# A change to a kernel

A Trainium2 kernel in raw Bass. Each change is traced through the code before it is run; then its result is given, and at the end why.

## The inputs

From the reference program:

~~~python
D_MODEL = 2048
BATCH = 1
SEQ = 256
DEPTH = 1
CHUNK = 64
LEFT_CHUNKS = 8
BAND = LEFT_CHUNKS + 1
MIX_WIDTH = D_MODEL
ATTN_WIDTH = MIX_WIDTH // 2
POOL_WIDTH = MIX_WIDTH - ATTN_WIDTH
HEAD_DIM = 128
N_HEADS = ATTN_WIDTH // HEAD_DIM
REL_CLIP = 128
POOL_WINDOWS = (2, 4, 8, 16)
N_POOL_GROUPS = len(POOL_WINDOWS)
POOL_GROUP = POOL_WIDTH // N_POOL_GROUPS
IN_WIDTH = 3 * ATTN_WIDTH + POOL_WIDTH
D_FF = 5632
CONV_WIDTH = 3
NORM_EPS = 1e-6
DEPTH_2 = 2
Q_BLOCK = 128
N_A = DEPTH_2 // 2
N_B = DEPTH_2 - N_A
RWKV_HEAD = 64
RWKV_HEADS = D_MODEL // RWKV_HEAD
DECAY_LORA = max(32, int(round(1.8 * D_MODEL ** 0.5 / 32)) * 32)
AAA_LORA = max(32, int(round(1.8 * D_MODEL ** 0.5 / 32)) * 32)
GN_EPS = 64e-5
DIFF_HEADS = D_MODEL // 256
DIFF_HEAD_DIM = D_MODEL // DIFF_HEADS // 2
SUBLN_EPS = 1e-5
DEEPNORM_ALPHA = (2.0 * DEPTH_2) ** 0.25
DEEPNORM_BETA = (8.0 * DEPTH_2) ** -0.25
LN_EPS = 1e-5
_drawn_inputs = setup_inputs
def setup_inputs(seed=0):
    out = dict(first_inputs(seed))
    for name, value in second_inputs(seed + 1).items():
        if name != "x":
            out[name + "_2"] = value
    return out
def setup_inputs(seed=0):
    import zlib
    import numpy as np
    out = dict(_drawn_inputs(seed))
    spreads = {}
    factors = {'pre_mix_g': 2.82,
     'rel_bias': 3.571,
     'pool_scale': 2.963,
     'post_mix_g': 2.988,
     'pre_ffn_g': 3.003,
     'conv_b': 5.853,
     'post_ffn_g': 4.209,
     'a_w1_2': 60.31,
     'a_w2_2': 58.872,
     'a_k_k_2': 200.0,
     'a_k_a_2': 4.022,
     'a_gn_g_2': 50.032,
     'a_gn_b_2': 200.0,
     'b_subln_g_2': 8.0,
     'ln_b_2': 3.824}
    for name, (base, spread) in spreads.items():
        noise = np.random.default_rng([zlib.crc32(name.encode()), seed]).standard_normal(out[name].shape)
        drawn = base * np.exp(spread * noise) if base else spread * noise
        out[name] = __import__('jax').numpy.asarray(drawn.astype(out[name].dtype))
    for name, factor in factors.items():
        out[name] = (out[name] * factor).astype(out[name].dtype)
    return out
~~~

## The kernel

This version passes the check below. Parts that the changes do not touch are left out, as marked.

~~~python
import math
from contextlib import ExitStack
import numpy as np
import concourse.bass as bass
from concourse import mybir
F32 = mybir.dt.float32
F32R = mybir.dt.float32r
ALU = mybir.AluOpType
ACT = mybir.ActivationFunctionType
AX = mybir.AxisListType
ds = bass.ds
P = 128
T = 256
D = 2048
KD = D // P
FF = 5632
KF = FF // P
HALF = D // 2
HT = HALF // P
CHUNK = 64
NCH = T // CHUNK
# ... lines 22 to 30 left out
LORA = 96
# ... lines 32 to 37 left out
COL = {}
# ... lines 39 to 43 left out
CONSTS = [("ident", P), ("ones", P), ("headones", P), ("stack", CHUNK), ("quarter", CHUNK), ("headsel", CHUNK), ("pairsel", CHUNK), ("flip", P),
          ("band", 2 * T), ("dist", 2 * T), ("invcount", 4 * T), ("scan", T), ("tri", 2 * 2 * CHUNK), ("expand", D)]
CCOL = {}
# ... lines 47 to 51 left out
def constants():
    c = np.zeros((P, N_CONST), np.float32)
    def put(name, a):
        c[:, CCOL[name]:CCOL[name] + a.shape[1]] = a
    p = np.arange(P)[:, None]
    t = np.arange(T)[None]
    put("ident", np.eye(P))
# ... lines 59 to 65 stand in the diff
    put("flip", np.eye(P)[::-1])
    q = [p, p + P]
    seen = [(t // CHUNK) <= (x // CHUNK) for x in q]
    put("band", np.concatenate([np.where(s, 0.0, NEG) for s in seen], 1))
    put("dist", np.concatenate([np.where(s, np.abs(x - t), -100 * NEG) for s, x in zip(seen, q)], 1))
    put("invcount", np.concatenate([np.repeat(1.0 / np.minimum(t + 1, w), P, 0) for w in POOL_WINDOWS], 1))
    put("scan", np.repeat((t % CHUNK != 0), P, 0))
    h, s = p // 64, p % 64
    col = np.arange(2 * CHUNK)[None]
    same = (col // 64) == h
    tc = col[:, :64]
    put("tri", np.concatenate([same & (col % 64 > s), tc > s, tc >= s], 1))
    return c
KU = 4
UNIT_COLS = 256
RAW = 8
SPL = 4
class Counts:
    def __init__(self, eng):
        self.eng, self.n, self.reg = eng, {}, None
    def __call__(self, sem, k=1, what=""):
# ... lines 87 to 92 left out
    def total(self, sem, what=""):
        return self.n[(sem.name, what)]
    def loop(self, iters, per):
        return _Loop(self, iters, {(s.name, "") if not isinstance(s, tuple) else (s[0].name, s[1]): k for s, k in per.items()})
# ... lines 97 to 115 left out
def program(nc, h):
    root = ExitStack()
    sems = {}
    def sem(name):
        sems[name] = root.enter_context(nc.semaphore(name))
        return sems[name]
    def sb(scope, name, shape, dt=F32):
        return scope.enter_context(nc.sbuf_tensor(name, shape, dt))
    def dram(name, shape):
        return nc.dram_tensor(name, shape, F32, kind="Internal").ap()
    with root:
# ... lines 127 to 129 left out
        IDENT, ONES, HEADONES = (CF[:, CCOL[n]:CCOL[n] + P] for n in ("ident", "ones", "headones"))
        TRI2 = CF[:, NFIX:NFIX + P]
        TRI_S = CF[:, NFIX + P:NFIX + P + CHUNK]
        TRI_I = CF[:, NFIX + P + CHUNK:]
        QUARTER = CF[:, CCOL["quarter"]:CCOL["quarter"] + CHUNK]
# ... lines 135 to 137 left out
        RAWW = sb(root, "raw_w", [P, RAW, KU, UNIT_COLS])
# ... lines 139 to 148 left out
        with ExitStack() as s1:
            B1, B1H, B1L = operand_buffer(s1, "mix")
            Z = sb(s1, "z", [P, 2 * KD, T])
# ... lines 152 to 157 left out
            with ExitStack() as s2:
                VTOK = sb(s2, "v_tok", [P, 8, 2, P])
                POOLW = sb(s2, "pool_w", [P, 4, 2, 2 * P])
                PA = sb(s2, "pool_a", [P, HT, T])
                PB = sb(s2, "pool_b", [P, HT, T])
                HANK = sb(s2, "bias_hankel", [P, 8, 384])
                FLIP = sb(s2, "flip", [P, P])
                BAND = sb(s2, "band", [P, 2, T])
                INVC = sb(s2, "invcount", [P, 4, T])
                SS = sb(s2, "scores", [P, 2, 2, T])
                PT = sb(s2, "probs_t", [P, 2, 384])
                ST = sb(s2, "softmax_stats", [P, 2, 4])
        with ExitStack() as s1:
# ... lines 171 to 175 left out
            CV = sb(s1, "conv", [P, 4, T])
            GE = sb(s1, "gate", [P, 2, T])
            HG = sb(s1, "gated", [P, 2, T])
        with ExitStack() as s1:
            K, V = (sb(s1, n, [P, KD, T]) for n in ("k", "v"))
            with ExitStack() as s2:
                RK = sb(s2, "r_kappa", [P, 2, KD, T])
                R, KAP = RK[:, 0, :, :], RK[:, 1, :, :]
# ... lines 184 to 192 left out
            with ExitStack() as s2:
                sb(s2, "place_of_r_kappa", [P, 2, KD, T])
                BET, BON = (sb(s2, n, [P, KD, T]) for n in ("beta", "bonus"))
                with ExitStack() as s3:
# ... lines 197 to 205 stand in the diff
                    GNT = sb(s3, "group_norm_temps", [P, 2, 4, T])
                    EXP4 = sb(s3, "head_expand", [32, D])
                    RS4 = sb(s3, "head_rstd", [32, 2, T])
# ... lines 209 to 213 left out
        with ExitStack() as s1:
            A5, A5H, A5L = operand_buffer(s1, "x_split")
            KS5, VS5, Q5, G5 = (sb(s1, n, [P, KD, T]) for n in ("k_shared", "v_shared", "q_diff", "silu_g_diff"))
            DIST = sb(s1, "distance", [P, 2, T])
# ... lines 218 to 220 left out
            LAM = sb(s1, "lambda", [P, 4])
            OSQ = sb(s1, "o_squares", [P, 2, 2, T])
# ... lines 223 to 232 left out
        BANKS = root.enter_context(nc.psum_tensor("acc", [P, 4, 2 * T], F32))
        ACC = [BANKS[:, i, :] for i in range(4)]
        AUX = [root.enter_context(nc.psum_tensor(f"aux{i}", [P, 512], F32)) for i in range(4)]
# ... lines 236 to 253 left out
        dstep, gstep = sem("dve_step"), sem("pool_step")
# ... lines 255 to 270 left out
        kk_norm, kk_ready, kk_wide = sem("kk_norm"), sem("kk_ready"), sem("kk_wide")
        exp_in, exp4_in = sem("expand_loaded"), sem("expand_loaded_again")
# ... lines 273 to 290 stand in the diff
        gn_sq_sum, gn_var, gn_rstd = sem("gn_sq_sum"), sem("gn_var"), sem("gn_rstd")
        gn_wide = sem("gn_rstd_wide")
# ... lines 293 to 309 left out
        STREAMS = [(3, A3H, A3L, V, A3), (0, B3H, B3L, R, B3), (1, A3H, A3L, K, A3), (2, B3H, B3L, V, B3)]
        W1S = RAWW[:, 0:3, :, :].rearrange("p a b c -> p (a b c)").rearrange("p (w k n) -> p w k n", w=2, k=KD)
        SCAN = tmp(30)
        FLAT = RAWW[:, :, :, :].rearrange("p a b c -> p (a b c)")
        EXP3 = FLAT[0:32, 22 * T:30 * T]
        H = CHUNK // 2
        def decay(f):
            return FLAT[:, (16 + 2 * (f % 2)) * T:][:, 0:NCH * (CHUNK + 1)].rearrange("p (c t) -> p c t", c=NCH)
        def by_chunk(x):
            return x.rearrange("p (c t) -> p c t", c=NCH)
# ... lines 320 to 337 stand in the diff
            def weights(iters, at, ku=KU, kt0=0, k0=0):
                with seen.loop(iters, {lo_made: RAW}) as i:
                    for b in range(2):
                        w, col = at(i, b)
                        wk = w.rearrange("(k p) n -> p k n", p=P)
                        for q in range(4):
                            u = 4 * b + q
                            sp.wait_ge(lo_made, seen(lo_made))
                            sp.dma_start(RAWW[:, u, 0:ku, :],
                                         wk[:, kt0 + q * ku:kt0 + (q + 1) * ku, ds(col, UNIT_COLS)])\
                              .then_inc(landed[u], 16)
            sp.dma_start(PV[:, :], h["params"]).then_inc(loaded, 16)
# ... lines 350 to 359 left out
            sp.wait_ge(lo_made, seen.total(lo_made) + RAW)
            for w, n in enumerate(("a_w1_2", "a_a1_2")):
                sp.dma_start(W1S[:, w, :, :], h[n][0].rearrange("(k p) n -> p k n", p=P)).then_inc(lora_in, 16)
            sp.dma_start(EXP3, h["consts"][0:32, CCOL["expand"]:CCOL["expand"] + D]).then_inc(exp_in, 16)
            sp.dma_start(SCAN, h["consts"][:, CCOL["scan"]:CCOL["scan"] + T]).then_inc(lora_in, 16)
            sp.wait_ge(acc_free, 4 + ALL_TILES)
            for w, n in enumerate(("a_w2_2", "a_a2_2")):
                sp.dma_start(W2S[:, w, :], h[n][0]).then_inc(lora_in, 16)
            def load_lt(f):
                sp.wait_ge(lt_stored[f % 2], 32 * (f // 2 + 1))
# ... lines 370 to 382 stand in the diff
                for hh in range(2):
                    dst = lt_dram[8 * f:8 * f + 8].rearrange("(c h) s t -> h s c t", h=2)[hh]
                    sp.dma_start(dst, (XS, US)[f % 2][64 * hh:64 * hh + 64, :, :]).then_inc(lt_stored[f % 2], 16)
                if f >= 1:
                    load_lt(f - 1)
            load_lt(KD - 1)
            sp.wait_ge(inverted, 1)
# ... lines 390 to 407 stand in the diff
            for w in (h["w_k_shared_2"], h["w_v_shared_2"]):
                weights(4, lambda i, b: (w, i * 512 + b * 256))
# ... lines 410 to 412 left out
            for q in range(4):
                sp.wait_ge(xn_ready, 4 + q + 1)
                sp.dma_start(out[:, 4 * q:4 * q + 4, :], X[:, 4 * q:4 * q + 4, :]).then_inc(stored, 16)
            sp.wait_ge(stored, 64)
        @block.gpsimd
        def _(pool):
# ... lines 419 to 421 left out
            pool.sem_inc(lo_made, RAW)
            pool.sem_inc(unit_done, SPL)
# ... lines 424 to 431 stand in the diff
                             (FLIP[:, :], h["consts"][:, CCOL["flip"]:CCOL["flip"] + P]),
                             (BAND[:, :, :], h["consts"][:, band0:band0 + 2 * T].rearrange("p (q t) -> p q t", q=2)),
                             (INVC[:, :, :], h["consts"][:, CCOL["invcount"]:CCOL["invcount"] + 4 * T].rearrange("p (g t) -> p g t", g=4))):
                pool.dma_start(dst, src).then_inc(side, 16)
            pool.wait_ge(acc_free, 4 + 32)
            pool.dma_start(POOLW[:, :, :, :], h["pool_w"][0].rearrange("g (c p) d -> p g c d", p=P)).then_inc(pool_w_in, 16)
            def link(ins):
                ins.then_inc(gstep, 1)
                pool.wait_ge(gstep, seen(gstep))
            pool.wait_ge(z_ready, 16)
            U = Z[:, 3 * HT:4 * HT, :]
            src, dst, first = U, PA, 0
            for n, w in enumerate(POOL_WINDOWS):
                r = w // 2
                link(pool.tensor_tensor(dst[:, first:, r:], src[:, first:, r:], src[:, first:, 0:T - r], ALU.add))
                link(pool.tensor_copy(dst[:, first:, 0:r], src[:, first:, 0:r]))
                src, dst, first = dst, (PB if dst is PA else PA), first + 2
            pool.wait_ge(side, 4 * 16)
            for g in range(4):
                W = (PA, PB)[g % 2][:, 2 * g:2 * g + 2, :]
                link(pool.tensor_tensor(W, W, INVC[:, g:g + 1, :].broadcast_to([P, 2, T]), ALU.mult))
# ... lines 453 to 465 stand in the diff
                    if f >= 2:
                        pool.wait_ge(tile_done, f - 1)
                    pool.tensor_tensor(tmp(24 + p), BON[:, f, :], BET[:, f, :], ALU.mult).then_inc(b1_ready, 1)
                if 1 <= s_ < KD + 1:
                    f, p = s_ - 1, (s_ - 1) % 2
                    pool.wait_ge(decays, f + 1)
# ... lines 472 to 513 stand in the diff
                pool.tensor_tensor(gnt(1, f), gnt(1, f), G4[:, f, :], ALU.mult).then_inc(gn_gated, 1)
            pool.wait_ge(gn_ready, KD)
# ... lines 516 to 522 left out
        def _(pe):
            seen = Counts(pe)
            seen(lo_made, RAW)
            def gemm(iters, op, gates, ku=KU, side=None, side_per={}, between=None):
                def body(between=None):
                    for b in range(2):
                        if b == 1 and between is not None:
                            between()
                        for q in range(4):
# ... lines 532 to 534 left out
                            for f in range(2):
# ... lines 536 to 538 left out
                                for k in range(ku):
# ... lines 540 to 542 left out
                                    first, last = kt == 0, kt == 4 * ku - 1
                                    pe.matmul(out, wh, op[:, kt, :, :].rearrange("p h t -> p (h t)"), start=first, stop=False)
                                    mm = pe.matmul(out[:, 0:T], wl, op[:, kt, 0, :], start=False, stop=last)
# ... lines 546 to 561 left out
            def sum_of(x, bank, ready=None, done=None):
                def side(i):
                    if ready is not None:
                        pe.wait_ge(ready, seen(ready, 2))
                    for k in range(4):
                        last = isinstance(i, int) and i == 3 and k == 3
                        mm = pe.matmul(bank[:, 0:T], ONES, x[:, ds(4 * i + k, 1), :], start=(isinstance(i, int) and i == 0 and k == 0), stop=last)
# ... lines 569 to 571 left out
            def square_sum():
                for j in range(4):
                    pe.wait_ge(sq_ready, seen(sq_ready))
                    for k in range(4):
                        mm = pe.matmul(AUX[0][:, 0:T], ONES, SQB[0][:, j % 2, k, :],
# ... lines 577 to 618 left out
            def pool_mix(n):
# ... lines 620 to 625 left out
                for c in range(2):
                    mm = pe.matmul(ACC[2 + n % 2][:, 0:T], POOLW[:, g, c, d * P:(d + 1) * P],
# ... lines 628 to 661 left out
            for w, x in enumerate((KAP, BET)):
                for k in range(KD):
                    mm = pe.matmul(AUX[w][0:LORA, 0:T], W1S[:, w, k, :], x[:, k, :], start=(k == 0), stop=(k == KD - 1))
                mm.then_inc(low_done, 1)
# ... lines 666 to 672 left out
            for n in range(2 * KD):
# ... lines 674 to 677 left out
                    pe.wait_ge(sig_ready, n - 3)
                pe.matmul(ACC[n % 4][:, 0:T], W2S[:, w, f * P:(f + 1) * P], LOW[:, w, :], start=True, stop=True).then_inc(lora_done, 1)
# ... lines 680 to 691 stand in the diff
                    pe.wait_ge(rk_ready, f + 1)
# ... lines 693 to 771 stand in the diff
                        pe.wait_ge(gn_centred, s_ - 1)
                    pe.matmul(AUX[s_ % 2][:, 0:T], HEADONES, BET[:, s_, :], start=True, stop=True).then_inc(gn_sum, 1)
# ... lines 774 to 793 left out
            for n in range(8):
                if n >= 4:
                    pe.wait_ge(v5_tok, n - 3)
                for j in range(4):
                    mm = pe.transpose(ACC[n % 4][:, j * P:(j + 1) * P], VS5[:, 4 * (n % 4) + j, (n // 4) * P:(n // 4 + 1) * P], IDENT)
                mm.then_inc(v5_turned, 1)
            def scores(n):
                if n >= 2:
                    pe.wait_ge(d_max, n - 1)
                for m in range(2):
                    for q in range(2):
                        mm = pe.matmul(AUX[2 * (n % 2) + m][:, q * T:(q + 1) * T], Q5[:, 2 * n + m, q * P:(q + 1) * P],
                                       KS5[:, 2 * n + m, :], start=(q == 0), stop=(q == 1))
                mm.then_inc(d_scored, 1)
            def turn(n):
# ... lines 809 to 811 left out
                for j, (q, kt) in enumerate(((0, 0), (1, 0), (1, 1))):
                    mm = pe.transpose(ACC[2][:, j * P:(j + 1) * P], SS5[:, n % 2, q, kt * P:(kt + 1) * P], IDENT)
                mm.then_inc(d_turned, 1)
            def pv(n):
# ... lines 816 to 819 left out
                for d in range(2):
                    pe.matmul(out[:, d * T:(d + 1) * T], VT5[:, 0, 2 * n + d, :], PT5[:, n % 2, 0:T], start=(d == 0), stop=False)
                    mm = pe.matmul(out[:, d * T + P:(d + 1) * T], VT5[:, 1, 2 * n + d, :], PT5[:, n % 2, T:384], start=False, stop=(d == 1))
# ... lines 823 to 826 left out
            for s_ in range(8 + 3):
# ... lines 828 to 833 left out
                if s_ >= 3:
                    n = s_ - 3
                    pe.wait_ge(o_out, n + 1)
                    for d in range(2):
                        mm = pe.matmul(ACC[3][0:32, 0:T], PAIRSEL[:, 30 - 2 * n:62 - 2 * n], OSQ[:, n % 2, d, :],
# ... lines 839 to 849 left out
        def _(act):
# ... lines 851 to 1036 left out
            for f in range(KD):
# ... lines 1038 to 1040 left out
                act.activation(tmp(16 + f % 4), K[:, f, :], ACT.Square, scale=PV[:, c:c + 1]).then_inc(kk_sq, 1)
# ... lines 1042 to 1046 left out
            act.activation(LOW[:, 1, :], AUX[1][0:LORA, 0:T], ACT.Copy).then_inc(low_ready, 1)
            for n in range(2 * KD):
# ... lines 1049 to 1051 left out
                act.activation((KAP, BET)[w][:, f, :], ACC[n % 4][:, 0:T], ACT.Sigmoid, bias=PV[:, b:b + 1]).then_inc(sig_ready, 1)
            for f in range(KD):
                p = f % 2
                act.wait_ge(l_ready, f + 1)
                if f >= 2:
                    act.wait_ge(tile_done, f - 1)
# ... lines 1058 to 1090 stand in the diff
                    act.wait_ge(gn_sq_sum, f - 3)
                act.activation(gnt(0, f), BET[:, f, :], ACT.Square).then_inc(gn_sq, 1)
            split(0)
            act.wait_ge(gn_var, 1)
            act.activation(RS4[:, 1, :], RS4[:, 0, :], ACT.Sqrt).then_inc(gn_rstd, 1)
            for f in range(KD):
                act.wait_ge(gn_gated, f + 1)
                act.activation(C4H[:, f, :], gnt(1, f), ACT.Copy).then_inc(gn_hi, 1)
# ... lines 1099 to 1104 left out
            def gain_and_bias(which, hi=None):
                for q in range(4):
                    act.wait_ge(xm_ready, 4 * which + q + 1)
                    for k in range(4):
                        kt = 4 * q + k
                        g, b = COL["ln_g_2"] + which * KD + kt, COL["ln_b_2"] + which * KD + kt
                        ins = act.activation(X[:, kt, :], X[:, kt, :], ACT.Identity, scale=PV[:, g:g + 1], bias=PV[:, b:b + 1])
# ... lines 1112 to 1160 left out
        def _(dve):
# ... lines 1162 to 1429 left out
            for n in range(4):
                dst = STREAMS[n][3]
# ... lines 1432 to 1447 left out
            for s_ in range(KD + 3):
# ... lines 1449 to 1459 left out
                if 1 <= s_ < KD + 1:
# ... lines 1461 to 1468 left out
                    dve.tensor_tensor(BON[:, f, :], AUX[2 + p][:, 0:T], V[:, f, :], ALU.mult).then_inc(tile_done, 1)
                if s_ >= 3:
                    f, p = s_ - 3, (s_ - 3) % 2
                    dve.wait_ge(lt_done, f + 1)
                    if f >= 2:
                        dve.wait_ge(lt_stored[p], 32 * (f // 2))
                    dve.tensor_tensor((XS, US)[p][:, :, :], ACC[p][:, 0:T].rearrange("p (c t) -> p c t", c=NCH),
                                      TRI_S.unsqueeze(1).broadcast_to([P, NCH, CHUNK]), ALU.mult).then_inc(lt_ready, 1)
            dve.wait_ge(inv_in, 32 * KD)
            dve.wait_ge(inv_init, 1)
            for s_ in range(H - 1):
                n, r = s_ + 1, H - 1 - s_
                o = OUTER[:, 0:2 * n * r].rearrange("p (b j t) -> p b j t", b=2, j=n)
                link(dve.tensor_tensor(o, LT[:, :, s_:s_ + 1, s_ + 1:].broadcast_to([P, 2, n, r]),
                                       TT[:, :, 0:n, s_:s_ + 1].broadcast_to([P, 2, n, r]), ALU.mult))
                part = TT[:, :, 0:n, s_ + 1:H]
                ins = dve.tensor_tensor(part, part, o, ALU.add)
# ... lines 1486 to 1552 stand in the diff
                    .then_inc(gn_centred, 1)
            dve.wait_ge(gn_sq_sum, KD)
            link(dve.tensor_scalar(RS4[:, 0, :], AUX[2][0:32, 0:T], 1.0 / CHUNK, GN_EPS, ALU.mult, ALU.add))
# ... lines 1556 to 1581 left out
            def layer_norm(which, bufs, tiles, lo=None):
# ... lines 1583 to 1589 left out
                wide = lambda v: v[:, :].unsqueeze(1).broadcast_to([P, 4, T])
# ... lines 1591 to 1606 left out
            for n in range(2):
                ins = dve.tensor_tensor(LAM[:, n:n + 1], PV[:, bl + 2 * n:bl + 2 * n + 1], PV[:, bl + 2 * n + 1:bl + 2 * n + 2], ALU.mult)
# ... lines 1609 to 1678 left out
~~~

## The check

Each version is built for the chip and then run in the instruction-level simulator with its race detector on. The run must end, and the outputs must be finite and agree with the reference within bounds. A version can fail by a data race, a semaphore race, a deadlock, NaN or inf, wrong values, a read of memory that it has not written, or a refusal by the build. The simulator fills memory that was never written with NaN and refuses most reads of bytes that still belong to an earlier tile. The race detector takes semaphore waits and drains, with what follows from them, as order. Queue order serves between TensorE's matmuls and transposes, except in the row-tile case below; on another engine it does not order a compute instruction's write after an earlier compute instruction's read, whatever the distance. It also counts as data races, when nothing orders them, two engines on one PSUM bank and 32-partition quadrant, reads included; two matmuls from different row tiles of one tiling mode into one bank and quadrant; and two Pool instructions in which different Q7 cores both read or both write the same 16 partitions, the cores being counted from each operand's start partition. A wait on an engine's compute instruction covers its earlier compute instructions. Most reads of SBUF or PSUM bytes last written under another tensor's name are refused, padding included.

## Change 1, to the kernel above

~~~diff
--- before.py
+++ after.py
@@ -59,7 +59,7 @@
     put("ones", np.ones((P, P)))
     put("headones", (p // 64 == np.arange(P)[None] // 64))
     put("stack", (p % 64 == np.arange(64)[None]))
-    put("quarter", (p // 64 == np.arange(64)[None] // 32) & (p % 64 < 32))
+    put("quarter", np.repeat(p % 64 < 32, 64, 1))
     put("headsel", (np.arange(64)[None] == 30 + p // 64))
     put("pairsel", np.repeat(np.arange(64)[None] // 2 == 15, P, 0))
     put("expand", (np.arange(D)[None] // 64 == p))
@@ -197,9 +197,9 @@
                     W2S = sb(s3, "lora_2", [LORA, 2, D])
                     LOW = sb(s3, "lora_low", [LORA, 2, T])
                 with ExitStack() as s3:
-                    FMB = sb(s3, "beta_k_v_blocks", [P, 2, 3, 4, P])
+                    sb(s3, "place_of_lora", [P, 12 * T])
                     XS, US, S = (sb(s3, n, [P, 4, CHUNK]) for n in ("wkv_x", "wkv_u", "wkv_s"))
-                    SBD, UBD = (sb(s3, n, [P, 4, P]) for n in ("wkv_s_blocks", "wkv_u_blocks"))
+                    sb(s3, "place_of_lora_2", [P, 4 * T])
                     OUTER = sb(s3, "outer", [P, 1024])
                     GCE = sb(s3, "chunk_decay", [P, KD, NCH])
                 with ExitStack() as s3:
@@ -273,18 +273,17 @@
         l_ready, ones_ready, decays = sem("log_decay"), sem("decay_ones"), sem("decays_ready")
         rk_ready, bonus_sum, b1_ready = sem("rk_product"), sem("bonus_sum"), sem("kk_a_ready")
         tile_done, pool_done = sem("tile_prepared"), sem("rho_ready")
-        blk_ready, lt_done, lt_ready = sem("beta_blocks"), sem("lt_done"), sem("lt_ready")
+        lt_done, lt_ready = sem("lt_done"), sem("lt_ready")
         lt_stored = [sem("lt_stored_even"), sem("lt_stored_odd")]
         inv_in, inv_init = sem("lt_loaded"), sem("inverse_started")
         inverted, t_stored = sem("inverted"), sem("inverse_stored")
-        fm_ready, kap_ready, prep_done, tok_done = sem("blocks_ready"), sem("kappa_blocks"), sem("pairs_done"), sem("tok_turned")
+        prep_done, tok_done = sem("pairs_done"), sem("tok_turned")
         pairs_read, rest_out, tok_out = sem("pairs_read"), sem("output_pairs_read"), sem("tok_ready")
         t_loaded = [sem("t_loaded_even"), sem("t_loaded_odd")]
-        t_zero, cross_zero = sem("t_zeroed"), sem("cross_zeroed")
-        vb_ready = sem("v_tok_blocks")
+        t_zero, s_read = sem("t_zeroed"), sem("wkv_s_read")
         v_done, vc_ready, w_done, ws_ready = sem("v_tok_turned"), sem("v_tok_ready"), sem("wkv_w_done"), sem("wkv_xw_ready")
         x_done, xs_ready, u_done, us_ready = sem("wkv_x_done"), sem("wkv_x_ready"), sem("wkv_u_done"), sem("wkv_u_ready")
-        s_done, s_ready, sbd_ready, ubd_ready = sem("wkv_s_done"), sem("wkv_s_ready"), sem("s_blocks"), sem("u_blocks")
+        s_done, s_ready = sem("wkv_s_done"), sem("wkv_s_ready")
         y_done, y_out = sem("wkv_y_done"), sem("wkv_y_out")
         g_loaded = sem("silu_g_loaded")
         gn_sum, gn_centred, gn_sq = sem("gn_sum"), sem("gn_centred"), sem("gn_squares")
@@ -320,18 +319,12 @@
         lt_dram, t_dram, g_dram = dram("lt_scratch", (P, CHUNK, CHUNK)), dram("t_scratch", (P, 2, H, H)), dram("g_scratch", (P, KD, T))
         LT = RAWW[:, 1:3, :, :].rearrange("p a b c -> p (a b c)").rearrange("p (b s t) -> p b s t", b=2, t=H)
         TT = RAWW[:, 5:7, :, :].rearrange("p a b c -> p (a b c)").rearrange("p (b s t) -> p b s t", b=2, t=H)
-        def blocks(m, kind):
-            return RAWW[:, 4 * m + kind // 2, 2 * (kind % 2):2 * (kind % 2) + 2, :].rearrange("p a c -> p (a c)")\
-                .rearrange("p (i c) -> p i c", i=4)
-        KBD, TBD, AKK, BT, KT, VBD = 0, 1, 2, 3, 4, 5
         def small(m, n):
-            return RAWW[:, 4 * m + 3, n, :].rearrange("p (i c) -> p i c", i=4)
-        ARK, ARB, VC = 0, 1, 2
-        def cross(m):
-            return OUTER[:, m * 512:(m + 1) * 512].rearrange("p (i c) -> p i c", i=4)
-        def diag(x):
-            return x.unsqueeze(2).broadcast_to([P, 4, 2, CHUNK])
-        MASK4 = HEADONES.rearrange("p (o h t) -> p o h t", o=1, h=2).broadcast_to([P, 4, 2, CHUNK])
+            return RAWW[:, 4 * m + n // 4, n % 4, :].rearrange("p (i c) -> p i c", i=4)
+        TB, CROSS, AKK, BT, KT, VTOK4, ARK, ARB = 0, 1, 4, 5, 6, 7, 8, 9
+        STEPS = [(g, c) for g in range(4) for c in range(NCH)]
+        def part(x, h, f, c):
+            return x[64 * h:64 * h + 64, f, c * CHUNK:(c + 1) * CHUNK]
         @block.sync
         def _(sp):
             seen = Counts(sp)
@@ -370,13 +363,14 @@
                 for b in range(2):
                     sp.dma_start(LT[8 * f:8 * f + 8, b, :, :], lt_dram[8 * f:8 * f + 8, b * H:(b + 1) * H, b * H:(b + 1) * H])\
                       .then_inc(inv_in, 16)
-            def load_t(g, c):
-                m = c % 2
+            def load_t(n):
+                g, c = STEPS[n]
+                m = n % 2
                 src = t_dram.rearrange("(f c h) b s t -> c h b s f t", c=NCH, h=2)
                 for hh in range(2):
                     for b in range(2):
                         at = 64 * hh + H * b
-                        sp.dma_start(blocks(m, TBD)[at:at + H, :, at:at + H], src[c, hh, b, :, ds(4 * g, 4), :])\
+                        sp.dma_start(small(m, TB)[at:at + H, :, H * b:H * b + H], src[c, hh, b, :, 4 * g:4 * g + 4, :])\
                           .then_inc(t_loaded[m], 16)
             for f in range(KD):
                 sp.wait_ge(lt_ready, f + 1)
@@ -390,18 +384,13 @@
             sp.dma_start(t_dram, TT).then_inc(t_stored, 16)
             sp.wait_ge(t_zero, 1)
             sp.wait_ge(t_stored, 16)
-            load_t(0, 0)
-            load_t(0, 1)
-            seen(y_done, 1)
-            with seen.loop(3, {y_done: 4}) as g:
-                for c in range(NCH):
-                    sp.wait_ge(y_done, seen(y_done))
-                    load_t(g + (c + 2) // NCH, (c + 2) % NCH)
-            for c in range(2):
-                sp.wait_ge(y_done, seen(y_done))
-                load_t(3, c + 2)
-            sp.wait_ge(y_done, 1 + 4 * NCH)
-            sp.wait_ge(y_out, 1 + 4 * NCH)
+            load_t(0)
+            load_t(1)
+            for n in range(2, 4 * NCH):
+                sp.wait_ge(y_done, n - 1)
+                load_t(n)
+            sp.wait_ge(y_done, 4 * NCH)
+            sp.wait_ge(y_out, 4 * NCH)
             sp.dma_start(EXP4[:, :], h["consts"][0:32, CCOL["expand"]:CCOL["expand"] + D]).then_inc(exp4_in, 16)
             sp.dma_start(G4[:, :, :], g_dram).then_inc(g_loaded, 16)
             weights(4, lambda i, b: (h["a_w_out_2"][0], i * 512 + b * 256))
@@ -424,8 +413,6 @@
             pool.sem_inc(acc_free, 4)
             pool.sem_inc(sq_free, 2)
             pool.sem_inc(sc_free, 2)
-            pool.sem_inc(y_done, 1)
-            pool.sem_inc(y_out, 1)
             pool.wait_ge(operand, 4)
             band0 = CCOL["band"]
             for dst, src in ((HANK[:, :, :], h["bias_rows"]),
@@ -453,13 +440,11 @@
                 pool.tensor_tensor(W, W, U[:, 2 * g:2 * g + 2, :], ALU.subtract).then_inc(pooled, 1)
             pool.wait_ge(g_ready, 8)
             pool.dma_start(g_dram, V[:, :, :]).then_inc(g_stored, 16)
-            def widen(dst, src):
-                return pool.tensor_tensor(dst.rearrange("p i (h t) -> p i h t", h=2), diag(src), MASK4, ALU.mult)
             pool.wait_ge(kk_summed, KD)
             for f in range(2):
                 z = pool.memset(decay(f)[:, :, 0:1], 1.0)
             z.then_inc(ones_ready, 1)
-            for s_ in range(KD + 2):
+            for s_ in range(KD + 1):
                 if s_ < KD:
                     f, p = s_, s_ % 2
                     pool.wait_ge(l_ready, f + 1)
@@ -472,42 +457,15 @@
                     pool.wait_ge(rk_ready, f + 1)
                     pool.tensor_copy(GCE[:, f, :], decay(f)[:, :, CHUNK])
                     pool.tensor_tensor(by_chunk(R[:, f, :]), by_chunk(R[:, f, :]), decay(f)[:, :, 1:], ALU.mult).then_inc(pool_done, 1)
-                if s_ >= 2:
-                    f, p = s_ - 2, s_ % 2
-                    pool.wait_ge(tile_done, f + 1)
-                    if f >= 2:
-                        pool.wait_ge(lt_done, f - 1)
-                    widen(FMB[:, p, 0, :, :], BET[:, f, :].rearrange("p (c t) -> p c t", c=NCH)).then_inc(blk_ready, 1)
             pool.wait_ge(tile_done, KD)
             pool.wait_ge(lt_done, KD)
             pool.wait_ge(pool_done, KD)
             link(pool.memset(TT[:, :, :, :], 0.0))
             pool.memset(TT.rearrange("p b s t -> p b (s t)")[:, :, 0:H * H:H + 1], 1.0).then_inc(inv_init, 1)
             for m in range(2):
-                z = pool.memset(blocks(m, TBD), 0.0)
+                pool.memset(small(m, CROSS), 0.0)
+                z = pool.memset(small(m, TB), 0.0)
             z.then_inc(t_zero, 1)
-            def widen_step(g, c, first=False):
-                m = c % 2
-                sl = lambda x: x[:, ds(4 * g, 4), c * CHUNK:(c + 1) * CHUNK]
-                if not first:
-                    pool.wait_ge(tok_done, seen(tok_done))
-                for n, x in enumerate((BET, K, V)):
-                    w = widen(FMB[:, m, n, :, :], sl(x))
-                w.then_inc(fm_ready, 1)
-                if not first:
-                    pool.wait_ge(x_done, seen(x_done))
-                widen(blocks(m, KBD), sl(KAP)).then_inc(kap_ready, 1)
-            widen_step(0, 0, True)
-            widen_step(0, 1, True)
-            pool.wait_ge(inverted, 1)
-            for m in range(2):
-                z = pool.memset(cross(m), 0.0)
-            z.then_inc(cross_zero, 1)
-            with seen.loop(3, {tok_done: 4, x_done: 4}) as g:
-                for c in range(NCH):
-                    widen_step(g + (c + 2) // NCH, (c + 2) % NCH)
-            for c in range(2):
-                widen_step(3, c + 2)
             pool.wait_ge(g_loaded, 16)
             for f in range(KD):
                 pool.wait_ge(gn_out, f + 1)
@@ -680,12 +638,13 @@
             for s_ in range(KD + 3):
                 if s_ >= 3:
                     f = s_ - 3
-                    pe.wait_ge(blk_ready, f + 1)
+                    pe.wait_ge(tile_done, f + 1)
                     if f >= 2:
                         pe.wait_ge(lt_ready, f - 1)
                     for c in range(NCH):
-                        mm = pe.matmul(ACC[f % 2][:, c * CHUNK:(c + 1) * CHUNK], FMB[:, f % 2, 0, c, :],
-                                       KAP[:, f, c * CHUNK:(c + 1) * CHUNK], start=(c == 0), stop=(c == NCH - 1))
+                        for h_ in range(2):
+                            mm = pe.matmul(ACC[f % 2][64 * h_:64 * h_ + 64, c * CHUNK:(c + 1) * CHUNK], part(BET, h_, f, c), part(KAP, h_, f, c),
+                                           start=(c == 0), stop=(c == NCH - 1))
                     mm.then_inc(lt_done, 1)
                 if s_ < KD:
                     f = s_
@@ -693,79 +652,75 @@
                     if f >= 2:
                         pe.wait_ge(tile_done, f - 1)
                     pe.matmul(AUX[2 + f % 2][:, 0:T], HEADONES, tmp(26 + f % 2), start=True, stop=True).then_inc(bonus_sum, 1)
-            def pairs(g, c, first=False):
-                m = c % 2
-                fm = FMB[:, m, :, :, :]
-                pe.wait_ge(fm_ready, seen(fm_ready))
-                if not first:
-                    pe.wait_ge(rest_out, seen(rest_out))
+            def halves(bank, n, lhs, rhs, start, stop):
                 for i in range(4):
-                    rho_kappa = RK[:, :, ds(4 * g + i, 1), c * CHUNK:(c + 1) * CHUNK]
-                    pe.matmul(ACC[0][:, i * P:(i + 1) * P], fm[:, 1, i, :], rho_kappa, start=(i == 0), stop=(i == 3))
-                    mm = pe.matmul(ACC[1][:, i * P:(i + 1) * P], fm[:, 0, i, :], rho_kappa, start=(i == 0), stop=(i == 3))
-                mm.then_inc(prep_done, 1)
-            def turns(g, c, first=False):
-                m = c % 2
-                if not first:
-                    pe.wait_ge(tok_out, seen(tok_out))
-                for n, bank in ((2, AUX[2]), (0, ACC[2]), (1, ACC[3])):
-                    for i in range(4):
-                        mm = pe.transpose(bank[:, i * P:(i + 1) * P], FMB[:, m, n, i, :], IDENT)
-                    if n == 2:
-                        mm.then_inc(v_done, 1)
-                mm.then_inc(tok_done, 1)
-            def four(bank, lhs, rhs, start, stop):
-                for i in range(4):
-                    mm = pe.matmul(bank[:, i * CHUNK:(i + 1) * CHUNK], lhs[:, i, :], rhs(i), start=(start and i == 0),
-                                   stop=(stop and i == 3))
+                    for h_ in range(2):
+                        mm = pe.matmul(bank[64 * h_:64 * h_ + 64, i * n:(i + 1) * n], lhs(h_, i), rhs(h_, i),
+                                       start=(start and i == 0), stop=(stop and i == 3))
                 return mm
-            def step(g, c, nxt):
-                m = c % 2
-                of = lambda x: (lambda i: x[:, i, :])
-                pe.wait_ge(pairs_read, seen(pairs_read))
-                pe.wait_ge(vc_ready, seen(vc_ready))
-                pe.wait_ge(kap_ready, seen(kap_ready))
-                mm = four(AUX[0], blocks(m, AKK), of(small(m, VC)), True, c == 0)
+            def stacked(x):
+                return lambda h_, i: x[64 * h_:64 * h_ + 64, i, :]
+            def at(x, n):
+                g, c = STEPS[n]
+                return lambda h_, i: part(x, h_, 4 * g + i, c)
+            def pairs(n):
+                g, c = STEPS[n]
+                rho_kappa = lambda h_, i: RK[64 * h_:64 * h_ + 64, :, 4 * g + i, c * CHUNK:(c + 1) * CHUNK]
+                if n:
+                    pe.wait_ge(rest_out, n)
+                halves(ACC[0], P, at(K, n), rho_kappa, True, True)
+                halves(ACC[1], P, at(BET, n), rho_kappa, True, True).then_inc(prep_done, 1)
+            def turns(n):
+                unit = lambda h_, i: IDENT[64 * h_:64 * h_ + 64, 64 * h_:64 * h_ + 64]
+                if n:
+                    pe.wait_ge(tok_out, n)
+                    pe.wait_ge(vc_ready, n)
+                halves(AUX[2], CHUNK, at(V, n), unit, True, True).then_inc(v_done, 1)
+                halves(ACC[2][:, 0:T], CHUNK, at(BET, n), unit, True, False)
+                halves(ACC[2][:, T:], CHUNK, at(K, n), unit, False, True).then_inc(tok_done, 1)
+            def step(n):
+                g, c = STEPS[n]
+                m = n % 2
+                sm = lambda k: stacked(small(m, k))
+                y = ACC[3][:, 0:T]
+                pe.wait_ge(pairs_read, n + 1)
+                pe.wait_ge(vc_ready, n + 1)
+                mm = halves(AUX[0], CHUNK, sm(AKK), sm(VTOK4), True, c == 0)
                 if c > 0:
-                    pe.wait_ge(s_ready, seen(s_ready))
-                    mm = four(AUX[0], blocks(m, KBD), of(S), False, True)
+                    pe.wait_ge(s_ready, 3 * g + c)
+                    mm = halves(AUX[0], CHUNK, at(KAP, n), stacked(S), False, True)
                 mm.then_inc(x_done, 1)
-                if nxt:
-                    pairs(*nxt)
-                pe.wait_ge(t_loaded[m], seen(t_loaded[m], 64))
-                pe.wait_ge(xs_ready, seen(xs_ready))
-                four(AUX[1], blocks(m, TBD), of(XS), True, True).then_inc(u_done, 1)
-                pe.wait_ge(tok_out, seen(tok_out, 1, "step"))
+                if n + 1 < len(STEPS):
+                    pairs(n + 1)
+                if n:
+                    pe.wait_ge(y_out, n)
+                if c > 0:
+                    halves(y, CHUNK, stacked(S), at(R, n), True, False).then_inc(s_read, 1)
+                pe.wait_ge(t_loaded[m], 64 * (n // 2 + 1))
+                pe.wait_ge(xs_ready, n + 1)
+                halves(AUX[1], CHUNK, sm(TB), stacked(XS), True, True).then_inc(u_done, 1)
+                pe.wait_ge(tok_out, n + 1)
                 if c < 3:
-                    four(AUX[3], blocks(m, KT), of(small(m, VC)), True, False)
-                pe.wait_ge(us_ready, seen(us_ready))
-                four(AUX[0], cross(m), of(US), True, True).then_inc(w_done, 1)
-                if nxt:
-                    turns(*nxt)
-                pe.wait_ge(ws_ready, seen(ws_ready))
-                four(AUX[1], blocks(m, TBD), of(XS), True, True).then_inc(u_done, 1)
-                pe.wait_ge(us_ready, seen(us_ready))
+                    halves(AUX[3], CHUNK, sm(KT), sm(VTOK4), True, False)
+                pe.wait_ge(us_ready, 2 * n + 1)
+                halves(AUX[0], CHUNK, sm(CROSS), stacked(US), True, True).then_inc(w_done, 1)
+                if n + 1 < len(STEPS):
+                    turns(n + 1)
+                pe.wait_ge(ws_ready, n + 1)
+                halves(AUX[1], CHUNK, sm(TB), stacked(XS), True, True).then_inc(u_done, 1)
+                pe.wait_ge(us_ready, 2 * n + 2)
                 if c < 3:
-                    four(AUX[3], blocks(m, BT), of(US), False, True).then_inc(s_done, 1)
-                pe.wait_ge(rest_out, seen(rest_out, 1, "step"))
-                y = AUX[1][:, T:]
-                four(y, blocks(m, VBD), of(small(m, ARK)), True, False)
-                if c > 0:
-                    pe.wait_ge(sbd_ready, seen(sbd_ready))
-                    four(y, SBD, lambda i: R[:, ds(4 * g + i, 1), c * CHUNK:(c + 1) * CHUNK], False, False)
-                pe.wait_ge(ubd_ready, seen(ubd_ready))
-                four(y, UBD, of(small(m, ARB)), False, True).then_inc(y_done, 1)
+                    halves(AUX[3], CHUNK, sm(BT), stacked(US), False, True).then_inc(s_done, 1)
+                pe.wait_ge(rest_out, n + 1)
+                halves(y, CHUNK, sm(VTOK4), sm(ARK), c == 0, False)
+                halves(y, CHUNK, stacked(US), sm(ARB), False, True).then_inc(y_done, 1)
             pe.wait_ge(lt_ready, KD)
-            pairs(0, 0, True)
-            turns(0, 0, True)
-            with seen.loop(3, {fm_ready: 4, rest_out: 4, (rest_out, "step"): 4, pairs_read: 4, tok_out: 4, (tok_out, "step"): 4,
-                               kap_ready: 4, vc_ready: 4, s_ready: 3, xs_ready: 4, ws_ready: 4, t_loaded[0]: 128, t_loaded[1]: 128,
-                               sbd_ready: 3, us_ready: 8, ubd_ready: 4}) as g:
-                for c in range(NCH):
-                    step(g, c, (g + (c + 1) // NCH, (c + 1) % NCH))
-            for c in range(NCH):
-                step(3, c, (3, c + 1) if c < 3 else None)
-            pe.wait_ge(y_out, 1 + 4 * NCH)
+            pe.wait_ge(pool_done, KD)
+            pairs(0)
+            turns(0)
+            for n in range(len(STEPS)):
+                step(n)
+            pe.wait_ge(y_out, 4 * NCH)
             for s_ in range(KD + 2):
                 if s_ < KD:
                     if s_ >= 2:
@@ -1058,33 +1013,30 @@
                     act.wait_ge(pool_done, f - 1)
                 act.activation(decay(f)[:, :, 1:], by_chunk(tmp(12 + p)), ACT.Exp, scale=DECAY)
                 act.activation(tmp(20 + p), tmp(12 + p), ACT.Exp, scale=-DECAY).then_inc(decays, 1)
-            def step(g, c, nxt):
-                m = c % 2
-                w4 = lambda bank: bank[:, 0:T].rearrange("p (i c) -> p i c", i=4)
-                act.wait_ge(x_done, seen(x_done))
-                act.activation(XS[:, :, :], w4(AUX[0]), ACT.Copy).then_inc(xs_ready, 1)
-                act.wait_ge(tok_done, seen(tok_done))
-                act.activation(blocks(m, BT), ACC[2][:, :].rearrange("p (i c) -> p i c", i=4), ACT.Copy)
-                act.activation(blocks(m, KT), ACC[3][:, :].rearrange("p (i c) -> p i c", i=4), ACT.Copy).then_inc(tok_out, 1)
-                act.wait_ge(u_done, seen(u_done))
-                act.activation(US[:, :, :], w4(AUX[1]), ACT.Copy).then_inc(us_ready, 1)
-                act.wait_ge(u_done, seen(u_done))
-                act.activation(US[:, :, :], w4(AUX[1]), ACT.Copy).then_inc(us_ready, 1)
-                if nxt:
-                    v_copy(*nxt)
-                act.wait_ge(y_done, seen(y_done))
-                act.activation(BET[:, ds(4 * g, 4), c * CHUNK:(c + 1) * CHUNK], w4(AUX[1][:, T:]), ACT.Copy).then_inc(y_out, 1)
-            def v_copy(g, c):
-                act.wait_ge(v_done, seen(v_done))
-                act.activation(blocks(c % 2, VBD), AUX[2][:, :].rearrange("p (i c) -> p i c", i=4), ACT.Copy).then_inc(vb_ready, 1)
+            w4 = lambda x: x.rearrange("p (i c) -> p i c", i=4)
+            def v_copy(n):
+                act.wait_ge(v_done, n + 1)
+                act.activation(small(n % 2, VTOK4), w4(AUX[2][:, 0:T]), ACT.Copy).then_inc(vc_ready, 1)
+            def step(n):
+                g, c = STEPS[n]
+                m = n % 2
+                act.wait_ge(x_done, n + 1)
+                act.activation(XS[:, :, :], w4(AUX[0][:, 0:T]), ACT.Copy).then_inc(xs_ready, 1)
+                act.wait_ge(tok_done, n + 1)
+                act.activation(small(m, BT), w4(ACC[2][:, 0:T]), ACT.Copy)
+                act.activation(small(m, KT), w4(ACC[2][:, T:]), ACT.Copy).then_inc(tok_out, 1)
+                act.wait_ge(u_done, 2 * n + 1)
+                act.activation(US[:, :, :], w4(AUX[1][:, 0:T]), ACT.Copy).then_inc(us_ready, 1)
+                act.wait_ge(u_done, 2 * n + 2)
+                act.activation(US[:, :, :], w4(AUX[1][:, 0:T]), ACT.Copy).then_inc(us_ready, 1)
+                if n + 1 < len(STEPS):
+                    v_copy(n + 1)
+                act.wait_ge(y_done, n + 1)
+                act.activation(BET[:, 4 * g:4 * g + 4, c * CHUNK:(c + 1) * CHUNK], w4(ACC[3][:, 0:T]), ACT.Copy).then_inc(y_out, 1)
             act.wait_ge(inverted, 1)
-            seen(y_done, 1)
-            v_copy(0, 0)
-            with seen.loop(3, {tok_done: 4, x_done: 4, u_done: 8, y_done: 4, v_done: 4}) as g:
-                for c in range(NCH):
-                    step(g, c, (g + (c + 1) // NCH, (c + 1) % NCH))
-            for c in range(NCH):
-                step(3, c, (3, c + 1) if c < 3 else None)
+            v_copy(0)
+            for n in range(len(STEPS)):
+                step(n)
             for f in range(KD):
                 act.wait_ge(gn_centred, f + 1)
                 if f >= 4:
@@ -1486,67 +1438,50 @@
                 if s_ < H - 2:
                     link(ins)
             ins.then_inc(inverted, 1)
-            wide = lambda x: x.rearrange("p i (h t) -> p i h t", h=2)
-            def read_pairs(g, c, first=False):
-                m = c % 2
-                dve.wait_ge(prep_done, seen(prep_done))
-                if not first:
-                    dve.wait_ge(y_done, seen(y_done))
-                k2 = ACC[0][:, :].rearrange("p (i x t) -> p i x t", i=4, x=2)
-                b2 = ACC[1][:, :].rearrange("p (i x t) -> p i x t", i=4, x=2)
-                tri_2 = TRI2.rearrange("p (o h t) -> p o h t", o=1, h=2).broadcast_to([P, 4, 2, CHUNK])
-                quarter = QUARTER.rearrange("p (o h t) -> p o h t", o=1, h=2).broadcast_to([P, 4, 2, H])
-                dve.tensor_tensor(wide(blocks(m, AKK)), diag(k2[:, :, 1, :]), tri_2, ALU.mult)
-                dve.tensor_tensor(wide(cross(m))[:, :, :, H:], b2[:, :, 1:2, H:].broadcast_to([P, 4, 2, H]), quarter, ALU.mult)\
+            def split_pairs(bank):
+                return bank.rearrange("p (i x t) -> p i x t", i=4, x=2)
+            def read_pairs(n):
+                m = n % 2
+                dve.wait_ge(prep_done, n + 1)
+                if n:
+                    dve.wait_ge(y_done, n - 1 or 1)
+                k2, b2 = split_pairs(ACC[0]), split_pairs(ACC[1])
+                dve.tensor_tensor(small(m, AKK), k2[:, :, 1, :], TRI_S.unsqueeze(1).broadcast_to([P, 4, CHUNK]), ALU.mult)
+                dve.tensor_tensor(small(m, CROSS)[:, :, H:], b2[:, :, 1, H:], QUARTER[:, 0:H].unsqueeze(1).broadcast_to([P, 4, H]), ALU.mult)\
                     .then_inc(pairs_read, 1)
-            def read_rest(g, c):
-                m = c % 2
+            def read_rest(n):
+                m = n % 2
                 tri_i = TRI_I.unsqueeze(1).broadcast_to([P, 4, CHUNK])
-                for n, bank in ((ARK, ACC[0]), (ARB, ACC[1])):
-                    ins = dve.tensor_tensor(small(m, n), bank[:, :].rearrange("p (i x t) -> p i x t", i=4, x=2)[:, :, 0, :], tri_i, ALU.mult)
+                for k, bank in ((ARK, ACC[0]), (ARB, ACC[1])):
+                    ins = dve.tensor_tensor(small(m, k), split_pairs(bank)[:, :, 0, :], tri_i, ALU.mult)
                 ins.then_inc(rest_out, 1)
-            def read_v(g, c, first=False):
-                m = c % 2
-                dve.wait_ge(vb_ready, seen(vb_ready))
-                v2 = wide(blocks(m, VBD))
-                dve.tensor_tensor(small(m, VC), v2[:, :, 0, :], v2[:, :, 1, :], ALU.add).then_inc(vc_ready, 1)
-            def step(g, c, nxt):
-                if nxt:
-                    read_pairs(*nxt)
-                dve.wait_ge(w_done, seen(w_done))
+            def step(n):
+                g, c = STEPS[n]
+                more = n + 1 < len(STEPS)
+                if more:
+                    read_pairs(n + 1)
+                dve.wait_ge(w_done, n + 1)
                 dve.tensor_tensor(XS[:, :, :], AUX[0][:, 0:T].rearrange("p (i c) -> p i c", i=4), XS[:, :, :], ALU.add).then_inc(ws_ready, 1)
-                if c > 0:
-                    if not nxt:
-                        dve.wait_ge(y_done, 4 * NCH)
-                    dve.wait_ge(s_ready, seen(s_ready))
-                    dve.tensor_tensor(wide(SBD[:, :, :]), diag(S[:, :, :]), MASK4, ALU.mult).then_inc(sbd_ready, 1)
-                if nxt:
-                    read_rest(*nxt)
-                dve.wait_ge(us_ready, seen(us_ready, 2))
-                dve.tensor_tensor(wide(UBD[:, :, :]), diag(US[:, :, :]), MASK4, ALU.mult).then_inc(ubd_ready, 1)
-                if c > 0:
-                    dve.wait_ge(sbd_ready, seen(sbd_ready))
+                if more:
+                    read_rest(n + 1)
                 if c < 3:
-                    dve.wait_ge(s_done, seen(s_done))
+                    dve.wait_ge(s_done, 3 * g + c + 1)
                     ps = AUX[3][:, 0:T].rearrange("p (i c) -> p i c", i=4)
                     if c > 0:
+                        dve.wait_ge(s_read, 3 * g + c)
                         link(dve.tensor_tensor(S[:, :, :], ps, S[:, :, :], ALU.add))
                         ps = S[:, :, :]
-                    dve.tensor_tensor(S[:, :, :], ps, GCE[:, ds(4 * g, 4), c:c + 1].broadcast_to([P, 4, CHUNK]), ALU.mult)\
+                    elif g > 0:
+                        dve.wait_ge(s_read, 3 * g)
+                    dve.tensor_tensor(S[:, :, :], ps, GCE[:, 4 * g:4 * g + 4, c:c + 1].broadcast_to([P, 4, CHUNK]), ALU.mult)\
                        .then_inc(s_ready, 1)
-                if nxt:
-                    read_v(*nxt)
             dve.wait_ge(t_stored, 16)
-            dve.wait_ge(cross_zero, 1)
-            read_pairs(0, 0, True)
-            read_rest(0, 0)
-            read_v(0, 0)
-            with seen.loop(3, {prep_done: 4, y_done: 4, us_ready: 8, s_done: 3, dstep: 2, s_ready: 3, w_done: 4, vb_ready: 4, sbd_ready: 3}) as g:
-                for c in range(NCH):
-                    step(g, c, (g + (c + 1) // NCH, (c + 1) % NCH))
-            for c in range(NCH):
-                step(3, c, (3, c + 1) if c < 3 else None)
-            dve.wait_ge(y_out, 1 + 4 * NCH)
+            dve.wait_ge(t_zero, 1)
+            read_pairs(0)
+            read_rest(0)
+            for n in range(len(STEPS)):
+                step(n)
+            dve.wait_ge(y_out, 4 * NCH)
             for f in range(KD):
                 dve.wait_ge(gn_sum, f + 1)
                 dve.scalar_tensor_tensor(BET[:, f, :], AUX[f % 2][:, 0:T], -1.0 / CHUNK, BET[:, f, :], ALU.mult, ALU.add)\
~~~

### Trace

1. Hunks, in order.
- Constants: `quarter` becomes 1 where `p % 64 < 32`, in all 64 columns.
- SBUF: `FMB`, `SBD`, `UBD` give way to placeholders of `12 * T` and `4 * T`.
- Semaphores: the block semaphores go; `s_read` is added.
- Views: `small(m, n)` is `RAWW` slot `4 * m + n // 4`, row `n % 4`; new `STEPS`, `part`.
- SP: `load_t(n)` writes `small(m, TB)`; `y_done` waits become `n - 1`; final waits 16.
- Pool: the starting increments of `y_done` and `y_out` go; all `widen` work goes; memsets of `CROSS` and `TB` raise `t_zero`.
- PE: matmuls become 64-partition halves; `y` moves to `ACC[3]`; `BT` and `KT` share `ACC[2]`; absolute waits.
- ACT: copies into `VTOK4`, `BT`, `KT`; `v_copy` raises `vc_ready`.
- DVE: `read_pairs` waits `y_done, n - 1 or 1`; `read_v`, `SBD`, `UBD` go; waits on `s_read`.

2. Placement. `FMB` held 2·3·4·128 = 3072 elements, and `12 * T` = 3072. `SBD` plus `UBD` held 1024 = `4 * T`. `XS`, `US`, `S`, `OUTER` and `GCE` keep their addresses, and no printed line reads a placeholder.

3. Do the new views collide with `LT` (slots 1, 2) or `TT` (slots 5, 6)? `TB` and `CROSS` lie in slots 0 and 4, outside both, so the Pool memsets cannot touch the inversion. They follow the waits `tile_done, KD`, `lt_done, KD` and `pool_done, KD`. `AKK`, `BT`, `KT`, `VTOK4` lie in slots 1 and 5, `ARK` and `ARB` in 2 and 6. ACT writes m = 0 (over `LT`) after `act.wait_ge(inverted, 1)`. Its first write with m = 1 (over `TT`) is `v_copy(1)`, behind `u_done` 2, which follows `t_loaded[0]` 64, whose loads SP issues after `sp.wait_ge(t_stored, 16)`. DVE itself waits `t_stored, 16`. The store of `TT` is therefore finished before either overwrites it.

4. Are the halved matmuls legal, and do they collide? For `h_` = 0 both operands and the output start at partition 0; for `h_` = 1 all start at 64. The Trainium skill, "TensorE: Matmul & The Clock Gate", requires the tile position to match those start partitions, at 0, 32, 64 or 96. Row tile 0 writes quadrants 0 and 1 only, row tile 64 quadrants 2 and 3 only. The check counts a conflict per bank and quadrant, so these pairs never share one.

5. Start flags. The Trainium skill, "PSUM — Partial Sum Buffer", states that a starting matmul clears the written-bits of the whole bank on the quadrants it writes, and that a later one overwrites where the bit is clear. `start=(start and i == 0)` holds for both `h_`, so each half clears its own quadrants. In `turns`, `BET` starts `ACC[2]` and fills columns 0 to 255; `K` follows with start false into columns 256 to 511, finds clear bits and overwrites. For `y`, c > 0 starts with the `S` product, and c = 0 starts with `sm(VTOK4)` through `c == 0`. Each bank gets one start per group.

6. Waits that left with `widen`. Pool's `tile_done, f + 1` moves to `pe.wait_ge(tile_done, f + 1)`, reaching 16 at f = 15. Direct reads of `R` get `pe.wait_ge(pool_done, KD)`. The DVE writers of `K`, `V` and `KAP` are in lines left out.

7. Bank reuse, PE against readers.
- `ACC[0]`, `ACC[1]`: `pairs(0)` follows `lt_ready, KD`; `pairs(n)` waits `rest_out, n`, the last DVE read.
- `ACC[2]`, `AUX[2]`: `turns(n)` waits `tok_out, n` and `vc_ready, n`.
- `ACC[3]`: `y_out, n` precedes both possible first writes.
- `AUX[0]`: the `CROSS` product follows `xs_ready, n + 1`; the next x follows `ws_ready, n + 1`.
- `AUX[1]`: rewritten after `us_ready` 2n + 1 and 2n + 2.
- `AUX[3]`: n = 6 (g = 1, c = 2) waits `s_ready` 5; n = 4 is covered by n = 3 having waited `s_ready` 3.
Every rewrite has a wait in front of it.

8. `s_read` counts. PE raises it for c > 0, reaching 3g + c. DVE waits 1 at n = 1, 3 at n = 4, 11 at n = 14, each raised earlier in PE's program than the matching `s_done`. The values agree.

9. `y_done` on SP. With the starting increment gone, `y_done` equals the number of finished steps. `load_t(2)` overwrites `TB` of m = 0 and waits 1, the end of step 0; `load_t(15)` waits 14; the final waits are 16 after 16 steps. These are consistent.

10. `y_done` on DVE: can `dve.wait_ge(y_done, n - 1 or 1)` be met on the first trip? Values: n = 1 gives `0 or 1` = 1; n = 2 gives 1; n = 8 gives 7; n = 15 gives 14. `read_pairs(n)` is the first thing in DVE's `step(n - 1)`. For n = 2 it needs the end of PE step 0 while DVE is in step 1, which is reachable. For n = 1 it needs `y_done` 1 while DVE is at the top of step 0. In the passing code this wait was met by `pool.sem_inc(y_done, 1)`, which the diff removes. The only printed increment left is `halves(y, CHUNK, stacked(US), sm(ARB), False, True).then_inc(y_done, 1)`, the last line of PE's `step`.

11. Step 0 by hand. PE runs `pairs(0)` and `turns(0)`; DVE raises `pairs_read` 1 and `rest_out` 1; ACT raises `vc_ready` 1. PE forms x (`x_done` 1), runs `pairs(1)` (`prep_done` 2), passes `t_loaded[0]` 64 and `xs_ready` 1, raises `u_done` 1, passes `tok_out` 1 and `us_ready` 1, raises `w_done` 1, runs `turns(1)` and reaches `pe.wait_ge(ws_ready, n + 1)` with value 1. `ws_ready` comes from DVE's add into `XS`, which stands after `read_pairs(n + 1)` in `step(0)`. DVE has passed `prep_done` 2 and stands at `y_done` 1. PE needs `ws_ready` 1 before it can raise `y_done`; DVE needs `y_done` 1 before it can raise `ws_ready`. ACT stops at `u_done` 2, SP at `y_done` 1, Pool at `g_loaded` 16. The cycle does not depend on timing.

12. Remaining places. `XS` and `US` are rewritten by ACT behind `x_done` and `u_done`, which cover PE's earlier reads. `AKK`, `CROSS`, `ARK`, `ARB` of step n − 2 are covered by `prep_done` n + 1, raised in PE step n − 1. Columns 0 to 31 of `CROSS` and the off-diagonal parts of `TB` come from the memsets, awaited through `t_zero` by DVE and SP. In `load_t` both sides are 32 × 4 × 32, four DMAs making 64. DVE's local `part = TT[...]` belongs to its own function and leaves PE's `part` alone.

13. Weighing. Up to step 0 the printed accesses are ordered; the riskiest are the halved matmuls sharing a bank, kept apart by quadrant in step 4. A refusal or race there remains a small possibility. The cycle of step 11 is certain on every schedule and is met in the first recurrence step, before any output is stored. The forecast is a deadlock between DVE on `y_done` and PE on `ws_ready`.

Verdict before the run: it deadlocks (chance of passing: 2 in 100).

### Result

The version deadlocked.

~~~text
DeadlockException: Deadlock detected!
simulate(): machine quiescent with 58 timeline(s) still parked — deadlock:
  core 0 I-1064: parked on SemWait { wait: SyncWait { sync_type: semaphore, id: 206, ant_name: Some("wkv_y_done"), wait_mode: sem_ge_imm, wait_value: Some(1), wait_reg: None }, receive_overhead_ns: 0 }
  core 0 I-10866: parked on SemWait { wait: SyncWait { sync_type: semaphore, id: 202, ant_name: Some("wkv_u_done"), wait_mode: sem_ge_imm, wait_value: Some(2), wait_reg: None }, receive_overhead_ns: 8 }
  core 0 I-14743: parked on SemWait { wait: SyncWait { sync_type: semaphore, id: 206, ant_name: Some("wkv_y_done"), wait_mode: sem_ge_imm, wait_value: Some(1), wait_reg: None }, receive_overhead_ns: 7 }
[cut]
~~~

## Trying a fix

Step 11 found this: `wkv_y_done` with wait value 1 is DVE's `n - 1 or 1` at n = 1 and SP's `load_t(2)` wait; `wkv_u_done` 2 is ACT's. The message is cut before PE's `ws_ready`. The repair must drop only the n = 1 wait, which protects no earlier step.

~~~diff
--- before.py
+++ after.py
@@ -1444,6 +1444,6 @@
                 m = n % 2
                 dve.wait_ge(prep_done, n + 1)
-                if n:
-                    dve.wait_ge(y_done, n - 1 or 1)
+                if n > 1:
+                    dve.wait_ge(y_done, n - 1)
                 k2, b2 = split_pairs(ACC[0]), split_pairs(ACC[1])
                 dve.tensor_tensor(small(m, AKK), k2[:, :, 1, :], TRI_S.unsqueeze(1).broadcast_to([P, 4, CHUNK]), ALU.mult)
~~~

At n = 1 DVE now goes on after `prep_done` 2 and raises `ws_ready` 1, so PE reaches `y_done` 1. The m = 1 views are first used there, behind `t_stored` and `t_zero`; from n = 2 the old values stay and each is reachable. The risk is what the deadlock hid: values from the halved matmuls, a race in row tiles sharing a bank, or an order resting on left-out lines. The printed counts and quadrants agree, so passing is likely. Chance of passing: 85 in 100.

The patched version passed the check.

The run confirms that dropping the n = 1 wait removes the deadlock, and that nothing it hid fails the check; the patched version was not run on a chip. The patch cures the fault and gives up no overlap and no part of the change. The forecast's "The m = 1 views are first used there" is false: Pool's memsets and `load_t(1)` write some of them earlier. The code shows no other place to mend.

## Why change 1 failed

The rule comes from the code: of two increments, each standing behind a wait for the other, neither can come. In the passing kernel Pool's starting increment, `pool.sem_inc(y_done, 1)`, met this first wait. Step 1 has no predecessor in step n − 2 to wait for. A chip would hang too (not run): the Trainium skill, "Debugging Trainium Hangs", lists unsatisfiable semaphore waits as a cause.

The trace in hindsight. Steps 10 and 11 decide the case, and they hold. Step 12 is right that the buffers of step n − 2 are "covered by `prep_done` n + 1" alone: for n = 2, `prep_done` 3 orders PE's reads of step 0, and `ARK` and `ARB`, written by `read_rest`, rely on the same wait. Step 6 left the writers of `K`, `V` and `KAP` to left-out lines. The doubt in step 13 about the halved matmuls is settled for the checker only: the patched version keeps them; on a chip, not run.

To carry over. When a change removes a semaphore's starting increment or rewrites the counts of its waits, evaluate every wait for the first trips. Check that the increment it needs does not stand behind something the waiting engine has yet to raise.
